# A change to a kernel

A Trainium2 kernel in Tile. Each change is traced through the code before it is run; then its result is given, and at the end why.

## The inputs

From the reference program:

~~~python
D_MODEL = 1024
BATCH = 1
SEQ = 1024
DEPTH = 2
N_MIXERS = 2
N_A_LAYERS = (DEPTH + 1) // 2
N_B_LAYERS = DEPTH // 2
HGRN_EXPAND = 128
HGRN_HEADS = D_MODEL // HGRN_EXPAND
HGRN_HEAD_K = HGRN_EXPAND
HGRN_HEAD_V = D_MODEL // HGRN_HEADS
HGRN_CHUNK = 32
CONV_WIDTH = 31
D_FF = 4 * D_MODEL
DEEPNORM_ALPHA = (2.0 * DEPTH) ** 0.25
DEEPNORM_BETA = (8.0 * DEPTH) ** -0.25
LN_EPS = 1e-5
RMS_EPS = 1e-6
GATE_EPS = 1e-6
kernel_name = "hgrn2_conformer_interleaved_deepnorm"
_drawn_inputs = setup_inputs
def setup_inputs(seed: int = 0) -> dict:
    key = jax.random.key(seed)
    ks = jax.random.split(key, 20)
    D, F, K = D_MODEL, D_FF, CONV_WIDTH
    beta = DEEPNORM_BETA
    def nrm(k, shape, scale):
        return jax.random.normal(k, shape, jnp.float32) * scale
    x = nrm(ks[0], (BATCH, SEQ, D), 1.0)
    ln_mix_g = 1.0 + nrm(ks[1], (DEPTH, D), 0.02)
    ln_mix_b = nrm(ks[2], (DEPTH, D), 0.02)
    ln_ffn_g = 1.0 + nrm(ks[3], (DEPTH, D), 0.02)
    ln_ffn_b = nrm(ks[4], (DEPTH, D), 0.02)
    ffn_w1 = nrm(ks[5], (DEPTH, D, F), D ** -0.5 * beta)
    ffn_w2 = nrm(ks[6], (DEPTH, F, D), F ** -0.5 * beta)
    col_scale = jnp.concatenate([jnp.ones((2 * D,), jnp.float32), jnp.full((D,), beta, jnp.float32),
                                 jnp.ones((D,), jnp.float32)])
    a_w_in = nrm(ks[7], (N_A_LAYERS, D, 4 * D), D ** -0.5) * col_scale
    a_lb_logits = nrm(ks[8], (N_A_LAYERS, D), 0.5)
    a_norm_g = 1.0 + nrm(ks[9], (N_A_LAYERS, D), 0.02)
    a_w_out = nrm(ks[10], (N_A_LAYERS, D, D), D ** -0.5 * beta)
    b_w_pw1 = nrm(ks[11], (N_B_LAYERS, D, 2 * D), D ** -0.5)
    b_b_pw1 = nrm(ks[12], (N_B_LAYERS, 2 * D), 0.02)
    b_w_dw = nrm(ks[13], (N_B_LAYERS, K, D), K ** -0.5)
    b_b_dw = nrm(ks[14], (N_B_LAYERS, D), 0.02)
    b_ln_g = 1.0 + nrm(ks[15], (N_B_LAYERS, D), 0.02)
    b_ln_b = nrm(ks[16], (N_B_LAYERS, D), 0.02)
    b_w_pw2 = nrm(ks[17], (N_B_LAYERS, D, D), D ** -0.5 * beta)
    b_b_pw2 = nrm(ks[18], (N_B_LAYERS, D), 0.02)
    return {"x": x, "ln_mix_g": ln_mix_g, "ln_mix_b": ln_mix_b, "ln_ffn_g": ln_ffn_g, "ln_ffn_b": ln_ffn_b,
            "ffn_w1": ffn_w1, "ffn_w2": ffn_w2,
            "a_w_in": a_w_in, "a_lb_logits": a_lb_logits, "a_norm_g": a_norm_g, "a_w_out": a_w_out,
            "b_w_pw1": b_w_pw1, "b_b_pw1": b_b_pw1, "b_w_dw": b_w_dw, "b_b_dw": b_b_dw,
            "b_ln_g": b_ln_g, "b_ln_b": b_ln_b, "b_w_pw2": b_w_pw2, "b_b_pw2": b_b_pw2}
def setup_inputs(seed=0):
    import zlib
    import numpy as np
    out = dict(_drawn_inputs(seed))
    spreads = {}
    factors = {'a_norm_g': 8.0,
     'b_b_pw1': 8.0,
     'b_b_dw': 7.133,
     'b_ln_g': 8.0,
     'b_ln_b': 8.0,
     'b_b_pw2': 4.16}
    for name, (base, spread) in spreads.items():
        noise = np.random.default_rng([zlib.crc32(name.encode()), seed]).standard_normal(out[name].shape)
        drawn = base * np.exp(spread * noise) if base else spread * noise
        out[name] = __import__('jax').numpy.asarray(drawn.astype(out[name].dtype))
    for name, factor in factors.items():
        out[name] = (out[name] * factor).astype(out[name].dtype)
    return out
~~~

## The kernel

This version passes the check below. Parts that the changes do not touch are left out, as marked.

~~~python
from contextlib import ExitStack
from math import prod
import concourse.bass as bass
import concourse.tile as tile
from concourse import mybir
from concourse.masks import make_identity
F32 = mybir.dt.float32
F32R = mybir.dt.float32r
I32 = mybir.dt.int32
AF = mybir.ActivationFunctionType
ALU = mybir.AluOpType
PSUM = bass.MemoryType.PSUM
P = 128
D = 1024
S = 1024
KB = D // P
H = 8
HT = 512
NTB = HT // P
TAPS = 31
PAD = TAPS - 1
NFC = 8
ALPHA = 4.0 ** 0.25
LN_EPS = 1e-5
RMS_EPS = 1e-6
GATE_EPS = 1e-6
QSCALE = 2.0**-30
NRM, LB, BPW1, BDW, CLG, CLB, TAP = 0, 8, 16, 32, 40, 48, 56
NPAR = TAP + KB * TAPS
KBYTES = 220
PAIRS = [("q", 0), ("q", 1), ("q", 2), ("q", 3), ("g", 0), ("q", 4), ("q", 5), ("q", 6), ("g", 1), ("q", 7), ("g", 2), ("g", 3)]
NPOOL = 12
SEQ = "P00 P01 P02 P03 P04 P05 P06 P07 P10 P11 P12 P13 N0 P14 F0 P15 S0 P16 P17 UA0 UA1 UA2 UA3 UA4 N1 UA5 F1 UA6 S1 UA7 UB0 UB1 UB2 UB3 UB4 UB5 UB6 UB7"
ORDER = (1, 2, 6, 5, 7, 3, 4)
class Ring:
    def __init__(self, views):
        self.views, self.at = list(views), 0
    def __call__(self):
        self.at += 1
        return self.views[(self.at - 1) % len(self.views)]
class Slots:
    def __init__(self, nc, vector, slots, raws=None, spare=None, rate=0, when=()):
        self.nc, self.vector, self.slots, self.raws = nc, vector, slots, raws
        self.queue, self.todo, self.behind = [], [], []
        self.spare, self.rate, self.when, self.made = spare, rate, when, 0
    def plan(self, aps):
        self.todo.extend(aps)
    def split(self, slot, raw, c=slice(None)):
        self.nc.scalar.copy(out=slot[:, 0, c], in_=raw[:, c])
        self.vector.tensor_tensor(out=slot[:, 1, c], in0=raw[:, c], in1=slot[:, 0, c].bitcast(F32), op=ALU.subtract)
    def load(self, pieces=1):
        src, slot = self.todo.pop(0), self.slots()
# ... lines 53 to 68 left out
    def count(self, slot):
        if self.spare:
            self.made += 1
            if self.made in self.when and self.made * self.rate // 8 > (self.made - 1) * self.rate // 8:
                self.spare(slot[:, 1, :1].bitcast(F32))
    def ahead(self, n):
        while self.todo and len(self.queue) < n:
            for _ in self.load():
                pass
    def take(self, n=1):
        self.ahead(n)
        got, self.queue = self.queue[:n], self.queue[n:]
        return got
class Forms(Slots):
    def __init__(self, nc, vector, slots, raws, sums, spare=None, rate=0, when=()):
        super().__init__(nc, vector, slots, raws, spare, rate, when)
        self.sums = sums
    def form(self, raw):
        slot = self.slots()
        self.split(slot, raw)
        self.queue.append(slot)
        self.count(slot)
    def add(self, x, y, out=None):
        out = self.sums() if out is None else out
        self.vector.tensor_tensor(out=out, in0=x, in1=y, op=ALU.add)
        return out
# ... lines 95 to 115 left out
    def ahead(self, n):
        while self.todo and len(self.queue) < n:
            units = self.todo[0]
            if isinstance(units[0], tuple):
                units = self.todo[0] = [self.unit(*u) for u in units]
            if all([next(u, units) is None for u in units]):
                continue
            self.todo.pop(0)
class Clocked:
    def __init__(self, engine, clock, cost):
        self.engine, self.clock, self.cost = engine, clock, cost
    def __getattr__(self, name):
        op = getattr(self.engine, name)
        def timed(*args, **kw):
            self.clock[0] += self.cost(name, args, kw)
            return op(*args, **kw)
        return timed
WAIT = object()
class Background:
    def __init__(self):
        self.jobs, self.pooled, self.chores = [], [], []
        self.pe, self.dve, self.pool, self.margin, self.hold = [0.0], [0.0], [0.0], 0.0, False
    def pump(self):
        now = self.pe[0] - self.margin
        while True:
            busy = False
            for jobs, clock in ((self.pooled, self.pool), (self.jobs, self.dve)):
                if jobs and clock[0] < now and not (self.hold and clock is self.pool):
                    busy |= self.step(jobs)
            if not busy:
                break
        for clock in (self.pool, self.dve):
            clock[0] = max(clock[0], now)
    @staticmethod
    def step(jobs):
        at = next(jobs[0], jobs)
        if at is jobs:
            jobs.pop(0)
        return at is not WAIT
    def flush(self, job):
        for jobs in (self.pooled, self.jobs):
            while job in jobs:
                self.step(jobs)
    def chore(self):
        if self.chores:
            self.chores.pop(0)()
    def done(self):
        while self.chores:
            self.chore()
def columns(ap):
    return prod(ap.shape[1:])
def vector_cost(name, args, kw):
    return 0.13 + columns(kw["out"] if "out" in kw else args[0]) / 900 if name != "bn_stats" else 0.65
def pool_cost(name, args, kw):
    return 0.1 + columns(kw["out"] if "out" in kw else args[0]) / 410
def tensor_cost(name, args, kw):
    return 0.013 + columns(args[0]) / 2390 if name == "matmul" else 0.112
def body(ctx, tc, d, out):
    nc = tc.nc
    cst = ctx.enter_context(tc.tile_pool(name="cst", bufs=1))
    stat = ctx.enter_context(tc.tile_pool(name="stat", bufs=4))
    dram = ctx.enter_context(tc.tile_pool(name="dram", bufs=1, space=bass.MemoryType.DRAM))
    space = ctx.enter_context(tc.tile_pool(name="space", bufs=1)).ring(KBYTES * 1024)
    banks = ctx.enter_context(tc.tile_pool(name="ps", bufs=1, space=PSUM)).tile([P, 8, HT], F32, name="ps")
    edge = [0]
    def view(kb, shape, dt=F32, name="t"):
        at, top = int(kb * 1024), KBYTES * 1024
        if at < edge[0]:
            if edge[0] < top:
                space.tile([P, (top - edge[0]) // 4], F32, name="gap")
            edge[0] = 0
        if at > edge[0]:
            space.tile([P, (at - edge[0]) // 4], F32, name="gap")
        edge[0] = at + (prod(shape) + 7) // 8 * 32
        return space.tile([P, *shape], dt, name=name)
    def ring(kbs, shape, name, dt=F32):
        return Ring([view(kb, shape, dt, name) for kb in kbs])
    def run(kb, n, size):
        return [kb + i * size for i in range(n)]
    def slots(kbs, name):
        return ring(kbs, (2, 1024), name, F32R)
    def raws(kbs, name="raw"):
        return ring(kbs, (1024,), name)
    def bank(ids):
        return Ring([banks[:, i] for i in ids])
    class Room:
        def __init__(self, parts, want):
            self.rings = {}
            parts = [list(p) for p in parts]
            for name, (shape, n, *dt) in sorted(want.items(), key=lambda w: -prod(w[1][0])):
                kb, at = (prod(shape) + 7) // 8 / 32, []
                for _ in range(n):
                    part = next(p for p in parts if p[1] - p[0] >= kb)
                    at.append(part[0])
                    part[0] += kb
                self.rings[name] = ring(at, shape, name, *dt)
        def __call__(self, name):
            return self.rings[name]()
# ... lines 214 to 218 left out
    def acc():
        return rings["mm"]()
    def aux():
        return rings["aux"]().rearrange("p (a b) -> p a b", a=NTB)
    def product(ps, parts, start=True):
        n = len(parts)
        for i, ((lh, ll), (rh, rl)) in enumerate(parts):
            tensor.matmul(ps, lh, rh, start=start and i == 0, stop=False, skip_group_check=not start)
            tensor.matmul(ps, lh, rl, start=False, stop=False, skip_group_check=not start)
            tensor.matmul(ps, ll, rh, start=False, stop=i == n - 1, skip_group_check=not start)
        bg.chore()
        bg.pump()
    def products(pss, lists):
        n = len(lists[0])
        for i in range(n):
            for ps, parts in zip(pss, lists):
                (lh, ll), (rh, rl) = parts[i]
                tensor.matmul(ps, lh, rh, start=i == 0, stop=False)
                tensor.matmul(ps, lh, rl, start=False, stop=False)
                tensor.matmul(ps, ll, rh, start=False, stop=i == n - 1)
    def two(t, *rest):
        return t[(slice(None), 0) + rest], t[(slice(None), 1) + rest]
    def narrow(w, xt):
        return [(two(w, slice(k * P, (k + 1) * P)), two(xt, k)) for k in range(KB)]
    def wide(xt, t, ws):
        return [(two(xt, k, slice(t * P, (t + 1) * P)), two(ws[k // 2], slice((k % 2) * HT, (k % 2 + 1) * HT))) for k in range(KB)]
    def half_x(kb, name):
        return view(kb, (2, KB, HT), F32R, name)
    order = ExitStack()
    order.enter_context(tc.manual_schedule(engines={getattr(mybir.EngineType, e) for e in ("PE", "Pool", "SP", "DVE", "Activation")}))
    par = cst.tile([P, NPAR], F32, name="par")
    ident = cst.tile([P, P], F32, name="ident")
    wide_t, rows = (HT,), (NTB, P)
    XF, VS, VO = {}, {}, {}
    x00, x10, x01, x11, t6 = [view(kb, (4, HT), F32, "xr") for kb in run(112, 5, 8)]
    a0, a1, a2, a3, s5 = [view(kb, (2, 1024), F32, "vr") for kb in run(152, 5, 8)]
    vd = [[dram.tile([P, NTB, HT], F32, name=f"vd{m}{n}") for n in range(2)] for m in range(2)]
    ticks, waiting = [0], []
    def later(n, job):
        if n:
            waiting.append((ticks[0] + n, job))
        else:
            job()
    def tick(n=1):
        for _ in range(n):
            ticks[0] += 1
            for at, job in [w for w in waiting if w[0] <= ticks[0]]:
                waiting.remove((at, job))
                job()
    sums = {}
    def block_sums(name, layer, c, after=None, gap=0):
        t = sums[name, layer, c] = dram.tile([4, P, 1024], F32, name=f"sum_{name}{layer}{c}")
        v, w = t.rearrange("a p n -> p a n"), d[name][layer, c].rearrange("a p n -> p a n")
        queue = nc.sync if after is not None else nc.gpsimd
        if after is not None:
            nc.sync.dma_start(out=t[0:4:2, 0, 0:1], in_=after)
        queue.dma_start(out=v[:, 0:2], in_=w[:, 0:4:2])
        later(gap // 2, lambda: queue.dma_start(out=v[:, 2:4], in_=w[:, 0:2]))
        parts = [lambda: nc.gpsimd.dma_start(out=v[:, 0:2], in_=w[:, 2:4], accum_op=ALU.add)]
        for i in (2, 3):
            parts.append(lambda i=i: nc.gpsimd.dma_start(out=v[:, i], in_=v[:, i - 1], accum_op=ALU.add, max_dma_last_dim=4096))
        for i, part in enumerate(parts):
            later((i + 1) * gap, part)
    to_sum = [(*of, c) for of in (("w2", 0), ("w2", 1)) for c in range(NFC)]
    def form(name, layer, c, i):
        w, t = d[name][layer, c], sums[name, layer, c]
        return {1: w[0], 2: w[1], 6: t[2], 5: t[1], 7: t[0], 3: t[3], 4: w[3]}[i]
    def cut(hi, lo, raw):
        nc.scalar.copy(out=hi, in_=raw)
        vector.tensor_tensor(out=lo, in0=raw, in1=hi.bitcast(F32), op=ALU.subtract)
    def form_x(i):
        XF[i] = view({1: 0, 2: 16, 6: 32, 5: 48, 7: 64, 3: 80, 4: 96}[i], (2, 4, HT), F32R, f"xf{i}")
    def form_v(i):
        at = {1: (80, 88), 2: (96, 104), 5: (192, 200), 6: (208, 80), 7: (192, 200), 3: (208, 184), 4: (192, 200)}[i]
        VS[i] = [view(kb, (2, 1024), F32R, "vw") for kb in at]
    def outs_v(i):
        VO[i] = [view({1: 64, 6: 144, 5: 112, 4: 136}[i] + 2 * t, wide_t, F32, "vo") for t in range(NTB)]
    def cut_x(i, raw, ks=range(4)):
        if i not in XF:
            form_x(i)
        for k in ks:
            cut(XF[i][:, 0, k], XF[i][:, 1, k], raw[:, k])
    def cut_v(i, raw):
        form_v(i)
        for j in range(2):
            cut(VS[i][j][:, 0], VS[i][j][:, 1], raw[:, j])
    def load_x(raw, n, k0):
        for k in (0, 2):
            nc.sync.dma_start(out=raw[:, k : k + 2], in_=d["xT"][n, :, k0 + k : k0 + k + 2, :])
    def load_v(raw, m, i0):
        for j in range(2):
            nc.sync.dma_start(out=raw[:, j], in_=d["wv"][2 * m + i0 // 2, j])
    def v_form(i):
        return [[(two(XF[i], k, slice(t * P, (t + 1) * P)), two(VS[i][k // 2], slice((k % 2) * HT, (k % 2 + 1) * HT))) for k in range(4)] for t in range(NTB)]
    def v_out(i, t):
        ps = banks[:, 4 + t] if i in (2, 5, 3) else banks[:, t]
        o = VO[{1: 1, 2: 1, 6: 6, 3: 6, 5: 5, 7: 5, 4: 4}[i]][t]
        if i in (1, 6, 5):
            nc.scalar.copy(out=o, in_=ps)
            return
        if i == 4:
            nc.scalar.activation(o, ps, AF.Copy, scale=-1.0)
        elif i == 7:
            vector.scalar_tensor_tensor(out=o, in0=o, scalar=-1.0, in1=ps, op0=ALU.mult, op1=ALU.subtract)
# ... lines 323 to 325 left out
        nc.sync.dma_start(out=vd[m][n][:, t, :], in_=o)
    def v_products(i, jobs=()):
        for t, parts in enumerate(v_form(i)):
            product(banks[:, 4 + t] if i in (2, 5, 3) else banks[:, t], parts, i in (1, 2, 5))
            v_out(i, t)
            if t < len(jobs):
                jobs[t]()
            tick(4)
    for k in range(4):
        nc.sync.dma_start(out=x00[:, k], in_=d["xT"][0, :, k, :])
        nc.sync.dma_start(out=a0[:, k // 2, (k % 2) * HT : (k % 2 + 1) * HT], in_=d["wv"][0, k // 2, :, (k % 2) * HT : (k % 2 + 1) * HT])
    load_x(x10, 0, 4)
    load_v(a1, 0, 2)
    form_x(1)
# ... lines 340 to 350 left out
    nc.sync.dma_start(out=par, in_=d["par"])
    make_identity(nc, ident)
    nhalf = cst.tile([P, 8], F32, name="nhalf")
    nc.gpsimd.memset(nhalf, -0.5)
    qs = cst.tile([P, 1], F32, name="qs")
    nc.gpsimd.memset(qs, QSCALE)
    def power_m_half(dst, src, n):
        nc.gpsimd.tensor_tensor(out=dst, in0=src, in1=nhalf[:, :n], op=ALU.pow)
    def add_v(out, x, y):
        for j in range(2):
            vector.tensor_tensor(out=out[:, j], in0=x[:, j], in1=y[:, j], op=ALU.add)
    def diff(out, x, y, ks):
        for k in ks:
            vector.tensor_tensor(out=out[:, k], in0=x[:, k], in1=y[:, k], op=ALU.subtract)
    def minus(out, x, y, ks):
        for k in ks:
            vector.scalar_tensor_tensor(out=out[:, k], in0=x[:, k], scalar=-1.0, in1=y[:, k], op0=ALU.mult, op1=ALU.subtract)
    cut_x(2, x10)
    cut_v(2, a1)
    diff(x00, x00, x01, (0,))
    for k in range(4):
        if k < 3:
            diff(x00, x00, x01, (k + 1,))
        cut_x(5, x00, (k,))
    add_v(s5, a2, a3)
    for t in range(NTB):
        v_out(1, t)
    cut_v(5, s5)
    def x6(*ks):
        minus(t6, x00, x11, ks)
        cut_x(6, t6, ks)
    def x7(*ks):
        diff(x01, x11, x01, ks)
        cut_x(7, x01, ks)
    def x4(*ks):
        minus(x10, t6, x10, ks)
        cut_x(4, x10, ks)
    v_products(2, [lambda: x6(0, 1), lambda: x6(2, 3), lambda: add_v(s5, s5, a0), lambda: cut_v(6, s5)])
    outs_v(5)
    lg = par[:, LB : LB + H]
    sm = cst.tile([P, 4, H], F32, name="sm")
    lb, oml, nrm = cst.tile([P, H], F32, name="lb"), cst.tile([P, H], F32, name="oml"), cst.tile([P, H], F32, name="nrm")
    def bounds():
        vector.tensor_tensor(out=sm[:, 0], in0=lg, in1=lg, op=ALU.subtract)
        nc.scalar.activation(sm[:, 1], sm[:, 0], AF.Exp)
        vector.reciprocal(sm[:, 2], sm[:, 1])
        vector.tensor_tensor(out=sm[:, 3], in0=sm[:, 1], in1=sm[:, 2], op=ALU.mult)
        vector.tensor_tensor(out=lb, in0=sm[:, 3], in1=sm[:, 3], op=ALU.subtract)
        vector.tensor_scalar(out=oml, in0=lb, scalar1=-1.0, scalar2=1.0, op0=ALU.mult, op1=ALU.add)
        vector.tensor_scalar(out=nrm, in0=par[:, NRM : NRM + H], scalar1=1.0 / QSCALE, scalar2=None, op0=ALU.mult)
    v_products(5, [lambda: x7(0, 1), lambda: x7(2, 3), lambda: add_v(a2, a2, a0), lambda: add_v(a1, a1, s5)])
    cut_v(7, a2)
    x4(0, 1, 2, 3)
    outs_v(6)
    v_products(6, [bounds])
    v_products(7, [lambda: cut_x(3, x11, (0, 1)), lambda: cut_x(3, x11, (2, 3)), lambda: cut_v(3, a1)])
    outs_v(4)
    od = [[dram.tile([P, HT], F32, name=f"od{h}{n}") for n in range(2)] for h in range(H)]
    zd = [dram.tile([P, H, HT], F32, name=f"zd{n}") for n in range(2)]
    fs = ring((152, 156, 128, 132), (2, HT), "fs", F32R)
    free = [view(kb, wide_t, F32, "pr") for kb in run(112, 5, 2)]
    total = view(122, wide_t, F32, "total")
    made, blocks_of, at_block, at_form = [], {}, [0], [0]
    def load_block():
        p, b = divmod(at_block[0], 4)
        if p < len(PAIRS) and free:
            at_block[0] += 1
            raw = blocks_of[p, b] = free.pop(0)
            nc.sync.dma_start(out=raw, in_=d["wp"][p, b])
    def make_form(wait=1):
        p, i = divmod(at_form[0], 7)
        if p == len(PAIRS):
            return
        at_form[0] += 1
        i, b, s = ORDER[i], [blocks_of.get((p, k)) for k in range(4)], fs()
        hi, lo = s[:, 0], s[:, 1]
        made.append(s)
        def plus(out, x, y):
            vector.tensor_tensor(out=out, in0=x, in1=y, op=ALU.add)
# ... lines 430 to 435 left out
        def low():
            vector.tensor_tensor(out=lo, in0=raw, in1=hi.bitcast(F32), op=ALU.subtract)
            if i == 2:
                plus(b[0], b[0], b[2])
            if i in (5, 7, 3, 4):
                free.append(raw)
                load_block()
        def high():
            nc.scalar.copy(out=hi, in_=raw)
            later(wait, low)
        later(wait if i in (6, 5) else 0, high)
    level_ps, out_ps = (banks[:, k : k + 2].rearrange("p k (a b) -> p (k a) b", b=P) for k in (3, 5))
    state_ps = banks[:, 7].rearrange("p (a b) -> p a b", b=P)
    qk, gates, vts = {}, {}, {}
    def mul(o, a, b):
        vector.tensor_tensor(out=o, in0=a, in1=b, op=ALU.mult)
    def cutout(t, at, dims):
        return bass.AP(tensor=t.tensor, offset=t.offset + at, ap=[t.ap[0], *dims])
    def load_values(i, at=None):
        h, half = divmod(i, 2)
        vts[i] = vs() if at is None else at
        nc.sync.dma_start(out=vts[i], in_=vd[h // 4][half][:, :, h % 4 * P : (h % 4 + 1) * P])
    def recurrence(h):
        B = qk[h]
        Q, K = B[:, 0], B[:, 1]
        n2 = 2 * HT
        F, T = p1("f"), p1("T")
        totals = {1: F}
        at = 0
        for n in (2, 4, 8, 16, 32, 64, 128):
            totals[n] = T[:, at : at + n2 // n]
            at += n2 // n
        def total(n):
            t = totals[n].rearrange("p (b s) -> p s b", s=2)
            mul(totals[2 * n], t[:, 0], t[:, 1])
        def scale(n):
            nb = n2 // (2 * n)
            o = cutout(Q, n, [[n2 - n, 2], [2 * n, nb], [1, n]])
            mul(o, o, cutout(totals[n], 0, [[1, 2], [2, nb], [0, n]]))
        def levels(a, b):
            for s in range(0, n2, P):
                tensor.matmul(level_ps[:, s // P, :], a[:, s : s + P], b[:, s : s + P], start=True, stop=True)
        def put(i):
            vector.copy_predicated(A, mask[:, i : i + 1, :].to_broadcast([P, 2 * NTB, P]).bitcast(I32), level_ps)
        vector.tensor_scalar(out=F, in0=K, scalar1=GATE_EPS, scalar2=None, op0=ALU.max)
        mul(Q, Q, F)
        total(1)
        later(1, lambda: nc.scalar.activation(K, K, AF.Identity, bias=qs, scale=-QSCALE))
        yield
        scale(1)
        yield
        total(2)
        scale(2)
        yield
        rt, kd = p1("rt"), p1("kd")
        total(4)
        vector.reciprocal(rt, totals[4])
        yield
        other, mine = [[n2 - 4, 2], [8, P], [1, 4]], [[n2 + 4, 2], [8, P], [1, 4]]
        nc.scalar.copy(out=cutout(kd, 4, other), in_=cutout(B, 4, other))
        mul(cutout(kd, 0, mine), cutout(B, 0, mine), cutout(rt, 0, [[1, 2], [2, P], [0, 4]]))
        yield
        scale(4)
        total(8)
        yield
        levels(K, Q)
        total(16)
        later(1, lambda: (scale(8), put(1)))
        yield
        levels(kd[:, 1], kd[:, 0])
        total(32)
        later(1, lambda: put(0))
        yield
        if h == H - 1:
            load_values(2 * h, F[:, :HT].rearrange("p (a b) -> p a b", a=NTB))
        levels(K, Q)
        total(64)
        later(1, lambda: scale(16))
        yield
        for n in (32, 64):
            for s in range(0, n2, 2 * n):
                c, r = divmod(s, P)
                tensor.matmul(level_ps[r : r + n, c, r + n : r + 2 * n], K[:, s : s + n], Q[:, s + n : s + 2 * n], start=True, stop=True)
            if n == 32:
                later(1, lambda: scale(32))
                yield
        dec = p1("dec")
        later(1, lambda: (scale(64), put(2), vector.tensor_copy(out=dec, in_=totals[P])))
        yield
        nk = 2 * NTB - 1
        for c in range(nk):
            tensor.transpose(level_ps[:, c, :], K[:, c * P : (c + 1) * P], ident)
        kt = p1("kt")
        later(1, lambda: nc.scalar.copy(out=kt[:, :nk], in_=level_ps[:, :nk]))
        if h == H - 1:
            load_values(2 * h + 1, F[:, HT:].rearrange("p (a b) -> p a b", a=NTB))
        yield
        o, on = F.rearrange("p (a b) -> p a b", b=P), kt.rearrange("p a b -> p (a b)")
        ready, states = set(), [None]
        def settle(half):
            ss = stat.tile([P, 2, 4], F32, tag="ss", name="ss")
            cs = range(half * NTB, half * NTB + NTB)
            for c in cs:
                nc.scalar.activation(o[:, c], out_ps[:, c, :], AF.Square, scale=1.0 / QSCALE, accum_out=ss[:, 0, c % NTB : c % NTB + 1])
            nc.gpsimd.tensor_scalar(out=ss[:, 1], in0=ss[:, 0], scalar1=1.0 / P, scalar2=RMS_EPS, op0=ALU.mult, op1=ALU.add)
            power_m_half(ss[:, 0], ss[:, 1], 4)
            def rest():
                for c in cs:
                    nc.scalar.activation(o[:, c], out_ps[:, c, :], AF.Copy, scale=ss[:, 0, c % NTB : c % NTB + 1])
                ready.add(half)
            later(3, rest)
        def give(half):
            while half not in ready:
                tick()
            part, cs = slice(half * HT, (half + 1) * HT), slice(half * NTB, half * NTB + NTB)
            for c in range(half * NTB, half * NTB + NTB):
                tensor.transpose(out_ps[:, c, :], o[:, c], ident)
            def end():
                nc.scalar.activation(on[:, part], out_ps[:, cs].rearrange("p a b -> p (a b)"), AF.Copy, scale=nrm[:, h : h + 1])
                if h == H - 1:
                    lastly[half] = on[:, part]
                    done[h, half] = ticks[0]
                else:
                    later(2, store)
            def store():
                nc.sync.dma_start(out=od[h][half], in_=on[:, part])
                done[h, half] = ticks[0]
            later(1, end)
        def values(c):
            return vts[2 * h + c // NTB][:, c % NTB]
        def outer(cs):
            for c in cs:
                tensor.matmul(state_ps[:, c % NTB], kt[:, c, :], values(c), start=True, stop=True)
        def chain(cs):
            for c in cs:
                new = p1("state")
                if c == 0:
                    vector.tensor_copy(out=new, in_=state_ps[:, 0])
                else:
                    vector.scalar_tensor_tensor(out=new, in0=states[c], scalar=dec[:, c : c + 1], in1=state_ps[:, c % NTB], op0=ALU.mult, op1=ALU.add)
                states.append(new)
        def attend(cs):
            for c in cs:
                tensor.matmul(out_ps[:, c, :], A[:, c, :], values(c), start=True, stop=c == 0)
                if c:
                    tensor.matmul(out_ps[:, c, :], Q[:, c * P : (c + 1) * P], states[c], start=False, stop=True)
        outer(range(NTB))
        later(1, lambda: chain(range(NTB)))
        yield
        attend(range(NTB))
        outer(range(NTB, nk))
        later(1, lambda: (chain(range(NTB, nk)), settle(0)))
        yield
        attend(range(NTB, 2 * NTB))
        later(1, lambda: settle(1))
        if h < H - 2:
            for half in range(2):
# ... lines 593 to 597 left out
    lastly, done, stored = {}, {}, {}
    recs, active, pace, alone = [], [], [0.0, 0.0], [False]
    LAG = 9
    def take():
        at = owners["at"] % 4
        owners["at"] += 1
        assert owners.get(at) not in gates, owners[at]
        owners[at] = None
        return p1("t"), at
    owners = {"at": 0}
    def silu(out, t, then):
        sg = p1("sq")
        nc.scalar.activation(sg, t, AF.Sigmoid)
        later(2, lambda: (mul(out, t, sg), then()))
    def evacuate(p, i, st, ps):
        kind, j = PAIRS[p]
        m, n = {2: (0, 0), 7: (1, 1), 3: (0, 1)}.get(i, (1, 0))
        def gate(t, at):
            def then():
                gates[2 * j + m, n] = t
                owners[at] = (2 * j + m, n)
            return then
        if i in (1, 6, 5):
            st[i] = take()
            nc.scalar.copy(out=st[i][0], in_=ps)
            return
        if kind == "q" and j not in qk:
            qk[j] = p1("qk")
        part = slice(n * HT, (n + 1) * HT)
        def gated_key(src, scale):
            K = qk[j][:, 1, part]
            nc.scalar.activation(K, src, AF.Sigmoid, scale=scale)
            nc.scalar.activation(K, K, AF.Identity, bias=lb[:, j : j + 1], scale=oml[:, j : j + 1])
        if i == 4:
            if kind == "q":
# ... lines 633 to 635 left out
            sg = p1("sq")
            nc.scalar.activation(sg, ps, AF.Sigmoid, scale=-1.0)
            later(2, lambda: (vector.scalar_tensor_tensor(out=t, in0=ps, scalar=-1.0, in1=sg, op0=ALU.mult, op1=ALU.mult), gate(t, at)()))
            return
        t, at = st[{2: 1, 7: 5, 3: 6}[i]]
# ... lines 641 to 644 left out
        if kind == "g":
            later(1, lambda: silu(t, t, gate(t, at)))
        elif m == 0:
            later(1, lambda: silu(qk[j][:, 0, part], t, lambda: None))
        else:
            later(1, lambda: gated_key(t, 1.0))
    turn_of = {"z": 0, "a": 1, "b": 2}
    def pair_product(p, i, f, st):
        ps = banks[:, st["banks"]["a" if i == 2 else "b" if i in (5, 3) else "z"]]
        for k in range(4):
            (lh, ll), (rh, rl) = two(f, slice(k * P, (k + 1) * P)), two(XF[i], k)
            group = {"skip_group_check": i not in (1, 2, 5)}
            tensor.matmul(ps, lh, rh, start=i in (1, 2, 5) and k == 0, stop=False, **group)
            tensor.matmul(ps, lh, rl, start=False, stop=False, **group)
            tensor.matmul(ps, ll, rh, start=False, stop=k == 3, **group)
            if k == 3:
                later(1, lambda: evacuate(p, i, st, ps))
            slot()
    def step():
        if recs and (not active or len(active) == 1 and LAG <= active[0][2] <= LAG + 1):
            active.append([recs[0], recurrence(recs.pop(0)), 0])
        if not active:
            return False
        if len(active) == 1 and not (active[0][0] == H - 1 and active[0][2] >= LAG):
            alone[0] = not alone[0]
            if alone[0]:
                return True
        one = active[0]
        if len(active) == 2 and active[0][2] - active[1][2] > LAG:
            one = active[1]
        one[2] += 1
        if next(one[1], one) is one:
            active.remove(one)
        return True
    def slot():
        tick()
        gate_turn()
        pace[0] += pace[1]
        if pace[0] >= 1:
            pace[0] = pace[0] - 1 if step() else 0.0
    to_load, loaded, to_gate = [], [], []
    def gate_turn():
        now = ticks[0]
        if to_load and len(loaded) < 2 and done.get(to_load[0], now) <= now - 7:
            at = to_load.pop(0)
            u = p1("u")
            nc.sync.dma_start(out=u, in_=od[at[0]][at[1]])
            loaded.append((at, u, now))
        if loaded and loaded[0][0] in gates and loaded[0][2] <= now - 9:
            (h, half), u, _ = loaded.pop(0)
            g = gates.pop((h, half))
            mul(g, u, g)
            def store():
                nc.sync.dma_start(out=zd[half][:, h, :], in_=g)
                stored[h, half] = ticks[0]
            later(2, store)
    oT, ws = [None, None], [[None] * 4, [None] * 4]
    def part_in(hi, lo, src):
        nc.scalar.copy(out=hi, in_=src)
        later(2, lambda: vector.tensor_tensor(out=lo, in0=src, in1=hi.bitcast(F32), op=ALU.subtract))
    staged = {}
    def fetch(n, kb):
        for i in range(4):
            staged[n, i] = view(kb + 4 * i, (1024,), F32, "raw")
            nc.sync.dma_start(out=staged[n, i], in_=d["wout"][n, i])
    def split_w(n, i, kb):
        ws[n][i] = view(kb, (2, 1024), F32R, "w")
        part_in(ws[n][i][:, 0], ws[n][i][:, 1], staged[n, i])
    def heads_in(half, a, b, kb):
        staged[half] = staged.get(half) or [view(kb + 4 * i, (2, HT), F32, "back") for i in range(3)]
        for h in range(a, b, 2):
            assert all(stored[k, half] <= ticks[0] - 4 for k in (h, h + 1))
            nc.sync.dma_start(out=staged[half][h // 2], in_=zd[half][:, h : h + 2, :])
    def split_heads(half, h):
        oT[half] = oT[half] or [half_x(32 * half, "oT")]
        o = oT[half][0]
        part_in(o[:, 0, h : h + 2], o[:, 1, h : h + 2], staged[half][h // 2])
    sixth = {}
    def bring(half):
        assert not loaded and not to_load and done[H - 2, half] <= ticks[0] - 4
        sixth[half] = p1("u")
        nc.sync.dma_start(out=sixth[half], in_=od[H - 2][half])
    def last_in(h, half, u):
        g = gates.pop((h, half))
        mul(u, u, g)
        later(1, lambda: part_in(oT[half][0][:, 0, h], oT[half][0][:, 1, h], u))
    def seam():
        plan = [
# ... lines 733 to 741 left out
        for n, job in plan:
            later(n, job)
    for _ in range(5):
        load_block()
    v_products(3, [lambda: cut_v(4, a3), make_form, make_form])
    v_products(4, [make_form])
    fs.views.append(view(160, (2, HT), F32R, "fs"))
    two_t, chunks = (2 * HT,), (2 * NTB, P)
    p1 = Room(
        ((144, 152), (164, 172), (136, 144), (172, KBYTES)),
        {
            "qk": ((2, 2 * HT), 3), "kd": ((2, 2 * HT), 1), "at": (chunks, 1), "f": (two_t, 1), "T": (two_t, 1), "kt": (chunks, 1), "t": (wide_t, 4),
            "sq": (wide_t, 2), "u": (wide_t, 2), "mask": ((3, P), 1), "rt": ((2 * P,), 1), "state": ((P,), 8), "dec": ((2 * NTB,), 2),
        },
    )
    vs = ring((124, 126), rows, "v")
    mask = p1("mask")
    A = p1("at")
    nc.sync.dma_start(out=mask, in_=d["mask"])
    nc.gpsimd.memset(A, 0.0)
    for i in range(2):
        load_values(i)
    make_form()
    tick(4)
    for p, (kind, j) in enumerate(PAIRS):
        st = {"banks": dict(turn_of)}
        turn_of = {"z": turn_of["a"], "a": turn_of["b"], "b": turn_of["z"]}
        pace[1] = 0.0 if p == 0 else 0.54 if p < 3 else 0.5
        if kind == "g" and p < len(PAIRS) - 1:
            to_load += [(2 * j, 0), (2 * j + 1, 1), (2 * j, 1), (2 * j + 1, 0)]
        if p == len(PAIRS) - 1:
            seam()
        for i in ORDER:
            if kind == "q" and i == 2:
                while any(a[0] <= j - 3 for a in active) or recs and recs[0] <= j - 3:
                    tick()
                    step()
            pair_product(p, i, made.pop(0), st)
            make_form()
            if (7 * p + ORDER.index(i)) % 6 == 1 and len(to_sum) > 4:
                block_sums(*to_sum.pop(0), gap=12)
        if kind == "q":
            later(4, lambda j=j: recs.append(j))
    early_out = ((0, 0), (1, 0), (2, 0))
    for k in range(KB):
        for (t, n), ps in zip(early_out, (banks[:, i] for i in range(3))):
            (lh, ll), (rh, rl) = wide(oT[0][0], t, ws[n])[k]
            tensor.matmul(ps, lh, rh, start=k == 0, stop=False)
            tensor.matmul(ps, lh, rl, start=False, stop=False)
            tensor.matmul(ps, ll, rh, start=False, stop=k == KB - 1)
            slot()
    while step():
        tick()
    tick(100)
    assert not waiting and not loaded and not to_load and not gates, (waiting, gates)
    order.close()
    oT = [o[0] for o in oT]
    def split(hi, lo, ps, scale=None):
        if scale is None:
            nc.scalar.copy(out=hi, in_=ps)
            vector.tensor_tensor(out=lo, in0=ps, in1=hi.bitcast(F32), op=ALU.subtract)
        else:
            nc.scalar.activation(hi, ps, AF.Copy, scale=scale)
            vector.scalar_tensor_tensor(out=lo, in0=ps, scalar=scale, in1=hi.bitcast(F32), op0=ALU.mult, op1=ALU.subtract)
    def vec(kb, name, layer):
        t = view(kb, (D,), F32, name)
        nc.sync.dma_start(out=t, in_=d[name][layer].partition_broadcast(P))
        return t
    def gain(kb, name, layer):
        return vec(kb, f"{name}_g", layer), vec(kb + 4, f"{name}_b", layer)
    def half_stats(bs, yt, j):
        vector.bn_stats(bs[:, j], yt[:, j * HT : (j + 1) * HT])
    def rstd_of(bs):
        mv = stat.tile([P, 5], F32, tag="mv", name="mv")
        vector.bn_aggr(mv[:, 0:2], bs)
        vector.tensor_scalar(out=mv[:, 2:3], in0=mv[:, 1:2], scalar1=LN_EPS, scalar2=None, op0=ALU.add)
        power_m_half(mv[:, 3:4], mv[:, 2:3], 1)
        return mv
    def moments(yt):
        bs = stat.tile([P, 2, 6], F32, tag="bs", name="bs")
        for j in range(2):
            half_stats(bs, yt, j)
        mv = rstd_of(bs)
        return mv[:, 0:1], mv[:, 3:4]
    def act_norm(yt, g, b, junk, behind=None):
        if behind is not None:
            nc.gpsimd.tensor_copy(out=junk[:, :1], in_=behind)
        m = stat.tile([P, 5], F32, tag="mv", name="mv")
        nc.scalar.activation(junk, yt, AF.Copy, accum_out=m[:, 0:1])
        vector.tensor_scalar(out=m[:, 1:2], in0=m[:, 0:1], scalar1=-1.0 / D, scalar2=None, op0=ALU.mult)
        nc.scalar.activation(junk, yt, AF.Square, bias=m[:, 1:2], accum_out=m[:, 2:3])
        vector.tensor_scalar(out=m[:, 3:4], in0=m[:, 2:3], scalar1=1.0 / D, scalar2=LN_EPS, op0=ALU.mult, op1=ALU.add)
        power_m_half(m[:, 4:5], m[:, 3:4], 1)
        vector.scalar_tensor_tensor(out=yt, in0=yt, scalar=m[:, 1:2], in1=g, op0=ALU.add, op1=ALU.mult)
        vector.scalar_tensor_tensor(out=yt, in0=yt, scalar=m[:, 4:5], in1=b, op0=ALU.mult, op1=ALU.add)
    def norm(yt, g, b):
        mu, rs = moments(yt)
        vector.scalar_tensor_tensor(out=yt, in0=yt, scalar=mu, in1=g, op0=ALU.subtract, op1=ALU.mult)
        vector.scalar_tensor_tensor(out=yt, in0=yt, scalar=rs, in1=b, op0=ALU.mult, op1=ALU.add)
    def turn(yt, xt, t, k0, nk):
        for k in range(0, nk, 4):
            pt = aux()
            for j in range(4):
                tensor.transpose(pt[:, j, :], yt[:, (k0 + k + j) * P : (k0 + k + j + 1) * P], ident)
            split(xt[:, 0, k : k + 4, t * P : (t + 1) * P], xt[:, 1, k : k + 4, t * P : (t + 1) * P], pt)
    def keep(half, t, src):
        nc.sync.dma_start(out=kept[half][t], in_=src)
    kept = [dram.tile([NTB, P, D], F32, name=f"kept{h}") for h in range(2)]
    hf = [[{i: dram.tile([P, 1024], F32, name=f"hf{l}_{c}_{i}") for i in ORDER} for c in range(NFC)] for l in range(2)]
    ha = [dram.tile([P, 2048], F32, name=f"ha{c}") for c in range(NFC)]
    ready = {}
    ahead = [("wpw1", (j, i)) for j in range(KB) for i in (1, 0)] + [("wpw2", (n, k)) for n in range(2) for k in range(4)] + [("w1", (i,)) for i in range(13)]
    def blocks(name, layer, c):
        return [d[name][layer, c, q] for q in range(4)]
    def forms_of(x, out, only=(5, 6, 7, 4)):
        t = {i: out(i) for i in only}
        if 5 in only:
            vector.tensor_tensor(out=t[5], in0=x[0][0], in1=x[0][1], op=ALU.subtract)
            vector.scalar_tensor_tensor(out=t[6], in0=t[5], scalar=-1.0, in1=x[1][1], op0=ALU.mult, op1=ALU.subtract)
        if 7 in only:
            vector.tensor_tensor(out=t[7], in0=x[1][1], in1=x[0][1], op=ALU.subtract)
        if 4 in only:
            vector.scalar_tensor_tensor(out=t[4], in0=t[6], scalar=-1.0, in1=x[1][0], op0=ALU.mult, op1=ALU.subtract)
        return t
# ... lines 866 to 880 left out
    def x1_form(t, i, src=None, k=0):
        turn(tt[t][i] if src is None else src, xf[i], t, k, 4)
    def x1_block(half, t):
        norm(y[half][:, t, :], g, b)
        if half == 0:
            bg.chores += [lambda: x1_form(t, 1, y[0][:, t, :]), lambda: x1_form(t, 2, y[0][:, t, :], 4)]
            return
        tt[t] = forms_of(yb[t], lambda i: (t4s if i == 4 else ts)(), (5, 6, 4))
        keep(0, t, y[0][:, t, :])
        if t < NTB - 1:
            bg.chores += [lambda: x1_form(t, 6), lambda: x1_form(t, 5)]
    for half in range(2):
        for t, n in early_out + ((0, 1), (1, 1), (3, 0), (2, 1), (3, 1)) if half == 0 else [(t, n) for t in range(NTB) for n in range(2)]:
            ps = acc()
            if half or (t, n) not in early_out:
                product(ps, wide(oT[half], t, ws[n]))
            yv = y[half][:, t, n * HT : (n + 1) * HT]
            vector.scalar_tensor_tensor(out=yv, in0=yv, scalar=ALPHA, in1=ps, op0=ALU.mult, op1=ALU.add)
            if n == 1:
                if half == 1 and t == 0:
                    early[0].ahead(1)
                x1_block(half, t)
                if half == 0 and t:
                    bg.chore()
    for e in early[1:]:
        e.ahead(2)
    def store(layer, c, i, q, src):
        dst = hf[layer][c][i].rearrange("p (q h n) -> p q h n", q=2, h=2)
        nc.sync.dma_start(out=dst if q is None else dst[:, q], in_=src)
    class Up:
        def __init__(self):
            self.zs, self.ws = bank((0, 1, 2, 5)), bank((6, 7))
            self.c = ring(run(56, 4, 2), wide_t, "c")
            self.hr = ring(run(168, 2, 8), (2, 2, HT), "hr")
            self.t = ring(run(184, 4, 2), (2, 256), "ht")
            self.of = {}
        def put(self, hr, m, n, t, src, scale):
            nc.scalar.activation(t, src, AF.Relu, scale=scale)
            nc.scalar.activation(hr[:, m, n], t, AF.Square)
        def settle(self, c):
            for q in range(2):
                self.first(self.of[c], q)
        def first(self, u, q):
            u["h", q] = self.hr()
            self.put(u["h", q], 0, 0, u[1, q], u[1, q], 1.0)
# ... lines 926 to 959 left out
        mine = hr if half == 0 else hr[:, :, 1]
# ... lines 961 to 979 left out
    def plan_down(layer, fw, fh):
        fw.plan([form("w2", layer, c, i) for i in ORDER for c in range(NFC)])
        fh.plan([hf[layer][c][i] for i in ORDER for c in range(NFC)])
    def down_all(y, fw, fh, after, then=None, first=None):
        z, w = [banks[:, gi] for gi in range(4)], [banks[:, 4 + gi] for gi in range(4)]
        place = {1: (0, 0, ALU.add), 2: (0, 0, ALU.add), 6: (0, 1, ALU.add), 5: (1, 1, ALU.subtract), 7: (1, 1, ALU.subtract)}
        place.update({3: (0, 1, ALU.add), 4: (1, 0, ALU.subtract)})
        def one(gi, i, f, h, start=False):
            half, tb = divmod(gi, 2)
            def tok(q):
                return slice(q * HT + half * 256 + tb * P, q * HT + half * 256 + (tb + 1) * P)
            parts = [(two(hp, tok(q)), two(fp, slice(q * HT, (q + 1) * HT))) for fp, hp in zip(f, h) for q in range(2)]
            product((w if i in (2, 5, 3) else z)[gi], parts, start)
        def into(gi, i):
            half, tb = divmod(gi, 2)
            m, n, op = place[i]
            yv, ps = y[half][:, n * 2 + tb, m * HT : (m + 1) * HT], (w if i in (2, 5, 3) else z)[gi]
            if i in (1, 6, 5, 4):
                vector.scalar_tensor_tensor(out=yv, in0=yv, scalar=ALPHA, in1=ps, op0=ALU.mult, op1=op)
            else:
                vector.tensor_tensor(out=yv, in0=yv, in1=ps, op=op)
# ... lines 1001 to 1032 left out
    def spare(after):
        if not hold:
            return
        slot, raw = hold
        now = stat.tile([P, 2, 4], F32, tag="ss", name="ss")[:, 0, :1]
        nc.vector.tensor_copy(out=now, in_=after)
        if staged:
# ... lines 1040 to 1042 left out
            ready[key] = tuple(dram.tile([P, 1024], F32, name=f"ready{len(ready)}_{i}") for i in range(2))
# ... lines 1044 to 1054 left out
    def x1_late(t):
        turn(y[1][:, t, :], xf[3], t, 4, 4)
        tt[t].update(forms_of(yb[t], lambda i: t7s(), (7,)))
        x1_form(t, 7)
        keep(1, t, y[1][:, t, :])
# ... lines 1060 to 1086 left out
    def residual(after):
        for half in range(2):
            for t in range(NTB):
                nc.gpsimd.tensor_copy(out=y[half][:, t, :1], in_=after)
                nc.sync.dma_start(out=y[half][:, t, :], in_=kept[half][t])
    xa, xb = half_x(64, "xa"), half_x(112, "xb")
    x2T, sT, x3T = [xa, xb], [xa, xb], [xa, None]
    def to_conv(half, t):
        def normed():
            if half == 0 and t % 2:
                norm(y[half][:, t, :], g, b)
            else:
                act_norm(y[half][:, t, :], g, b, (wa if half else fw).raws(), x2T[0][:, 1, KB - 1, 2 * P - 1 : 2 * P].bitcast(F32) if half else None)
            keep(half, t, y[half][:, t, :])
        if half == 0:
            normed()
        else:
            bg.chores.append(normed)
        bg.chores.append(lambda: turn(y[half][:, t, :], x2T[half], t, 0, KB))
    wa = Slots(nc, vector, slots([192, 200, 208, 96, 104, 176], "wa"), raws(run(20, 3, 4)))
    steps = [(w[:-1], int(w[-1])) for w in SEQ.split()]
    def plan_conv():
        for op, i in steps:
            if op in ("P0", "P1"):
                wa.plan([ready["wpw1", (i, 1)], ready["wpw1", (i, 0)]])
            elif op == "S":
                wa.plan([ready["wpw2", (n, k)] for n in range(2) for k in range(4)])
            elif op[0] == "U":
                wa.plan([ready.get(("w1", (4 * i + j,)) if op == "UA" else None, d["w1"][4 * i + j]) for j in range(4)])
        wa.ahead(2)
# ... lines 1117 to 1150 left out
    def tap(j, i):
        return par[:, TAP + j * TAPS + i : TAP + j * TAPS + i + 1]
# ... lines 1153 to 1167 left out
    def convolve(half, j, u, sums, other):
# ... lines 1169 to 1184 left out
        def back():
            pt = aux()
            for t in range(NTB):
                tensor.transpose(pt[:, t, :], cb[:, t * P : (t + 1) * P], ident)
            nc.scalar.copy(out=ct[half][:, :, j * P : (j + 1) * P], in_=pt)
            turned[0] += 1
            if j % 4 == 3:
                if j == 3:
                    cs[half] = stat.tile([P, NTB, 2, 6], F32, tag="cs", name="cs", bufs=1)
                for t in range(NTB):
                    half_stats(cs[half][:, t], ct[half][:, t, :], j // 4)
        late.append(back)
    def normalise(half):
# ... lines 1198 to 1201 left out
        mv = stat.tile([P, NTB, 5], F32, tag="mv4", name="mv", bufs=2)
# ... lines 1203 to 1219 left out
    def finish(half):
        st = sT[half]
        def one(j):
            pt = rings["aux"]()
            for t in range(NTB):
# ... lines 1225 to 1245 left out
        def back(t):
            turn(y[:, t, :], xt, t, 0, KB)
# ... lines 1248 to 1297 left out
        def end():
            for n in range(2):
                c = slice(n * HT, (n + 1) * HT)
                vector.scalar_tensor_tensor(out=yt[:, c], in0=yt[:, c], scalar=mu, in1=g[:, c], op0=ALU.subtract, op1=ALU.mult)
                vector.scalar_tensor_tensor(out=yt[:, c], in0=yt[:, c], scalar=rs, in1=b[:, c], op0=ALU.mult, op1=ALU.add)
                nc.sync.dma_start(out=out[r0 : r0 + P, c], in_=yt[:, c])
# ... lines 1304 to 1312 left out
    def cols(m, n):
        return m.reshape(KB, P, n, P).transpose(2, 1, 0, 3)
    def wide(m):
        return m.reshape(4, 2, P, 2, HT).transpose(3, 0, 2, 1, 4)
# ... lines 1317 to 1328 left out
    def chan(v):
        return v.reshape(-1, P).T
# ... lines 1331 to 1347 left out
def kernel(**inputs):
# ... lines 1349 to 1352 left out
    for name, a in _layout(inputs).items():
        arrays[f"in_{name}_dram"] = a
        aps[name] = nc.dram_tensor(f"in_{name}_dram", a.shape, mybir.dt.from_np(a.dtype), kind="ExternalInput").ap()
    out = nc.dram_tensor("out_0_dram", (S, D), F32, kind="ExternalOutput").ap()
# ... lines 1357 to 1361 left out
~~~

## The check

Each version is built for the chip and then run in the instruction-level simulator with its race detector on. The run must end, and the outputs must be finite and agree with the reference within bounds. A version can fail by a data race, a semaphore race, a deadlock, NaN or inf, wrong values, a read of memory that it has not written, or a refusal by the build. The simulator fills memory that was never written with NaN and refuses most reads of bytes that still belong to an earlier tile. Tile gives a tile its slot at its first write; tiles of one tag take their slots in the order in which the code first writes them, while other ready work may be reordered; a deadlock over slots is found when the kernel is built.

## Change 1, to the kernel above

~~~diff
--- before.py
+++ after.py
@@ -400,9 +400,8 @@
         vector.tensor_scalar(out=nrm, in0=par[:, NRM : NRM + H], scalar1=1.0 / QSCALE, scalar2=None, op0=ALU.mult)
     v_products(5, [lambda: x7(0, 1), lambda: x7(2, 3), lambda: add_v(a2, a2, a0), lambda: add_v(a1, a1, s5)])
     cut_v(7, a2)
-    x4(0, 1, 2, 3)
     outs_v(6)
-    v_products(6, [bounds])
+    v_products(6, [lambda: x4(0, 1), lambda: x4(2, 3), bounds])
     v_products(7, [lambda: cut_x(3, x11, (0, 1)), lambda: cut_x(3, x11, (2, 3)), lambda: cut_v(3, a1)])
     outs_v(4)
     od = [[dram.tile([P, HT], F32, name=f"od{h}{n}") for n in range(2)] for h in range(H)]
@@ -488,14 +487,14 @@
         scale(2)
         yield
         rt, kd = p1("rt"), p1("kd")
+        other, mine = [[n2 - 4, 2], [8, P], [1, 4]], [[n2 + 4, 2], [8, P], [1, 4]]
         total(4)
         vector.reciprocal(rt, totals[4])
-        yield
-        other, mine = [[n2 - 4, 2], [8, P], [1, 4]], [[n2 + 4, 2], [8, P], [1, 4]]
         nc.scalar.copy(out=cutout(kd, 4, other), in_=cutout(B, 4, other))
+        yield
         mul(cutout(kd, 0, mine), cutout(B, 0, mine), cutout(rt, 0, [[1, 2], [2, P], [0, 4]]))
-        yield
         scale(4)
+        yield
         total(8)
         yield
         levels(K, Q)
@@ -524,9 +523,9 @@
         yield
         nk = 2 * NTB - 1
         for c in range(nk):
-            tensor.transpose(level_ps[:, c, :], K[:, c * P : (c + 1) * P], ident)
+            tensor.transpose(out_ps[:, c, :], K[:, c * P : (c + 1) * P], ident)
         kt = p1("kt")
-        later(1, lambda: nc.scalar.copy(out=kt[:, :nk], in_=level_ps[:, :nk]))
+        later(1, lambda: nc.scalar.copy(out=kt[:, :nk], in_=out_ps[:, :nk]))
         if h == H - 1:
             load_values(2 * h + 1, F[:, HT:].rearrange("p (a b) -> p a b", a=NTB))
         yield
@@ -665,16 +664,15 @@
             active.append([recs[0], recurrence(recs.pop(0)), 0])
         if not active:
             return False
-        if len(active) == 1 and not (active[0][0] == H - 1 and active[0][2] >= LAG):
+        if not (len(active) == 1 and active[0][0] == H - 1 and active[0][2] >= LAG):
             alone[0] = not alone[0]
             if alone[0]:
                 return True
-        one = active[0]
-        if len(active) == 2 and active[0][2] - active[1][2] > LAG:
-            one = active[1]
-        one[2] += 1
-        if next(one[1], one) is one:
-            active.remove(one)
+        for one in list(active):
+            one[2] += 1
+            print('STEP',one[0],one[2],ticks[0])
+            if next(one[1], one) is one:
+                active.remove(one)
         return True
     def slot():
         tick()
@@ -766,7 +764,8 @@
     for p, (kind, j) in enumerate(PAIRS):
         st = {"banks": dict(turn_of)}
         turn_of = {"z": turn_of["a"], "a": turn_of["b"], "b": turn_of["z"]}
-        pace[1] = 0.0 if p == 0 else 0.54 if p < 3 else 0.5
+        print('PAIR',p,ticks[0])
+        pace[1] = 0.0 if p == 0 else 0.6 if p < 3 else 0.5
         if kind == "g" and p < len(PAIRS) - 1:
             to_load += [(2 * j, 0), (2 * j + 1, 1), (2 * j, 1), (2 * j + 1, 0)]
         if p == len(PAIRS) - 1:
~~~

### Trace

1. The hunks in diff order.
 - `x4(0, 1, 2, 3)` is split into two jobs inside `v_products(6, ...)`, and `bounds` becomes the third job. It touches `x10`, `t6`, `XF[4]`, `sm`, `lb`, `oml`, `nrm`.
 - In `recurrence`, the ACT copy into `kd` moves one yield earlier, and `scale(4)` moves into the step that holds the `kd` multiply.
 - The K transposes and the `kt` copy move from `level_ps` (banks 3, 4) to `out_ps` (banks 5, 6).
 - `step()` advances every active recurrence in one effective call, and every second call is skipped unless only the last head is active and it has reached step `LAG`. A print is added.
 - The pace for p = 1, 2 goes from 0.54 to 0.6. Another print is added.

2. Split of `x4`. `minus(x10, t6, x10, ks)` reads `t6`, last written by `x6` during `v_products(2)`. `cut_x(4, x10, ks)` creates `XF[4]` on its first call only (`if i not in XF`). `x10` was last read by `cut_x(2, x10)`. Form 4 is read first in `v_products(4)`, after forms 7 and 3. Could the later `XF[4]` view at 96..112 upset the `space` order? Between the old and new places lie `outs_v(6)` at 144..152 and then the form-6 products.
 `view` at 144 followed by a view at 96 means `at < edge[0]`. The code then fills a gap to the top and restarts, so addresses hold; the next view, from `outs_v(4)` at 136, is above 112 and gets a gap.
 The earlier tenant at 96..104 is `VS[2]`, last read by `v_products(2)`. No view that overlaps 96..112 is made between. The four blocks are cut in jobs 0 and 1, and all precede their reader.

3. `bounds` as job 2 of four writes `lb`, `oml`, `nrm` long before `gated_key` reads `lb`. The `par` DMA precedes it. Closed.

4. `kd` order. With n2 = 1024, `other` starts at B offset 4 with steps 1020, 8, 1: odd 4-blocks of Q and even 4-blocks of K. `scale(4)` multiplies exactly those positions, so the copy must precede it. It does: step 4 has the copy, step 5 has the multiply and `scale(4)`. `mine` (Q even, K odd) is untouched by `scale(4)`, so doing the multiply first is harmless. `rt` is 256 wide, as `totals[4]` is. The yield count before `levels(K, Q)` stays six, so step 7 is still the first level product.

5. Transposes in `out_ps`. Step 12 of head h writes chunks 0..6 (four in bank 5, three in bank 6), `later(1)` copies them to `kt`, and step 14 starts `attend` with `start=True`. Can the copy fall after `attend`? Effective calls are at least a tick apart even in `while step(): tick()`, and step 13 lies between, so program order is transpose, copy, attend, and Tile adds the waits. The Trainium skill's PSUM page says a `first_mm` matmul clears bits over the bank and quadrants. Each chunk's start matmul, except that of chunk 0, which has no second matmul, is followed at once by its single accumulating one, so bits left by the transposes do not matter. ACT reading and PE writing PSUM are legal.

6. Does head h−1 still need `out_ps` then? Head h at step 12 pairs with h−1 at step 21. The end of `recurrence` is partly left out, but the last printed `settle(1)` is at step 15, and head h−1 must end soon after, since a third head needs `len(active) == 1` with the other at 9 or 10. Reads of `out_ps` by `end` follow `give` by one tick. Closed as far as printed lines reach.

7. Lockstep order. Old order: h10, (h+1)1, h11, (h+1)2. New order is the same, but h's `later(1)` jobs now fall after (h+1)'s immediate lines. Pair (10,1): `scale(32)` of h reads T[960:992], while `total(1)` writes T[0:512]. Pair (11,2): `scale(64)` and the `dec` copy read T[992:1016], untouched until (h+1)'s steps 7 and 8. Pair (12,3): `total(2)` writes T[512:768], dead for h. Pair (14,5): `settle(0)` writes F as `o`, and (h+1)'s last use of F is step 2. Pair (16,7): `level_ps` has no reader left from h, since `put(2)` ran after step 11. `kd` and `rt` of h end at step 8, before (h+1)'s step 4. No value is overwritten early.

8. Pacing, because asserts depend on it. Head 0 is available at tick 32. At 0.6 the calls fall at 32, 34, 36, 37, 39, ..., and every second one is effective: step 9 at tick 61. Head 1 is available at 60 and is appended at 62. By tick 84 there are 32 calls, so head 0 is at 16 and head 1 at 7. At 0.5 the next effective call is 88: head 0 at 17.

9. At slot 88 the `a[0] <= j - 3` check runs for q3. If head 0 ends on its 17th resume there is no stall; the exact end is in lines left out. Under that count: head 1 at 9 on slot 92, head 2's first step at 96, head 3's at 132. Head 3 is at step 10 on slot 168. Head 4 becomes available in tick 172, run before the call at 172, where `active[0][2]` is 10 = `LAG + 1`: accepted, with nothing to spare. Then heads 5, 6 start at 208, 244, and head 6 is at 10 when head 7 appears at 284: again accepted at the edge.

10. If the generator takes 18 resumes, the stall loop pulls head 2 to slot 92 and head 3 to 128. Head 3 reaches 11 on slot 168, and head 4 waits for head 3's end. That delay could trip `assert owners.get(at) not in gates` or a check in `heads_in` or `bring`. The printed lines do not settle the count. The 0.6 brings head 0 to step 17 exactly at the slot-88 check, which fits an end there.

11. With the 17 count, under the old code head 7 would start near slot 290, so 284 is earlier. Head 5 ends at 272, well before the first `take` of pair 11 near 312, so `gates` can drain. `seam` is partly left out, and earlier completions only help its `done` and `stored` checks.

12. The prints run in Python while building and emit nothing to the chip.

13. Forecast: values, buffers and banks hold. The riskiest new access is the K transpose into `out_ps`, closed by the `kt` copy being emitted before step 14's `attend` and after the previous head's `end`. The residual risk is a build-time assert if the hidden resume count misses the window of step 9. A pass is the likelier outcome.

Verdict before the run: it passes the check (chance of passing: 63 in 100).

### Result

The version deadlocked.

~~~text
DeadlockException: Deadlock detected!
Tile at_750 (needed by I-779, InstMemset from kernel.py::759) is waiting for a slot of tag 'ring_66_107' of pool 'space' (bufs=1); live tiles on the bytes of that tag's free slots: vr_84.
Tile vo_411 (needed by I-427, InstTensorCopy from kernel.py::317) is waiting for a slot of tag 'ring_66_55' of pool 'space' (bufs=1); live tiles on the bytes of that tag's free slots: xr_80.
If tiles on the same bytes must be live at the same time, give one of them other bytes, for example with offset= or a larger ring window.
  line 1356, in kernel: with tile.TileContext(nc, schedule_with_timeline_sim=True) as tc, ExitStack() as ctx:
~~~

## Trying a fix

The second line of the message is the root. `outs_v(6)` places its outputs at 144 to 152, which are the bytes of `t6`, the last `xr` view. That makes xr_80 `t6` and vo_411 the output of `v_out(6, 0)`. `v_products` calls `v_out` before `jobs[t]`, so the split puts both reads of `t6` in `x4` behind that ACT copy. The copy waits for `t6` to be released, but on DVE `minus` for blocks 2 and 3 follows subtractions that need `cut_x` copies queued behind it on ACT. at_750 waiting on vr_84 (likely `a3`, read by the later `cut_v(4, a3)`) is a consequence. All four `minus` blocks must precede `outs_v(6)`; the cuts read only `x10` and may stay split. No other printed job reads bytes its outputs take.

~~~diff
--- before.py
+++ after.py
@@ -384,5 +384,4 @@
         cut_x(7, x01, ks)
     def x4(*ks):
-        minus(x10, t6, x10, ks)
         cut_x(4, x10, ks)
     v_products(2, [lambda: x6(0, 1), lambda: x6(2, 3), lambda: add_v(s5, s5, a0), lambda: cut_v(6, s5)])
@@ -401,4 +400,5 @@
     v_products(5, [lambda: x7(0, 1), lambda: x7(2, 3), lambda: add_v(a2, a2, a0), lambda: add_v(a1, a1, s5)])
     cut_v(7, a2)
+    minus(x10, t6, x10, range(4))
     outs_v(6)
     v_products(6, [lambda: x4(0, 1), lambda: x4(2, 3), bounds])
~~~

The last read of `t6` now precedes the first write at 144, so the copy waits only for earlier work. The split cuts read `x10`, whose bytes get their next tenants only after form 4 is cut, and `XF[4]` at 96 to 112 meets no output. No space is added. The error arose on leaving the context, so the build-time asserts likely held. Remaining risk lies in the new recurrence order and the left-out end of `recurrence`; a pass is likelier. Chance of passing: 82 in 100.

The patched version passed the check.

The run confirms that the cycle over `t6` is gone; the patched version was not run on a chip. The patch removes the cycle and keeps the cuts of form 4 split, but it gives up spreading the `minus` blocks between products. The try's "must precede `outs_v(6)`" is too strict: `outs_v(6)` only makes views, so preceding `v_out(6, 0)` is enough. By the same rule the four blocks could even follow that copy, if on DVE all of them stood ahead of the first subtraction of form 4's cut; that was not run. No other hunk was tested alone.

## Why change 1 failed

The rule is Tile's: overlapping tiles keep the program order of their first writes, and such a write waits for the last use of every earlier tile on its bytes, whichever part of that tile the use touches. A read traced after that write can therefore close a cycle when each engine keeps its order. Before the change, the whole call `x4(0, 1, 2, 3)` stood ahead of `v_products(6, ...)`, so the last use always came first.

On a chip. The build stops while the instructions are being ordered, so no program exists and nothing reaches a chip.

The trace in hindsight. Step 2 went wrong. It placed `outs_v(6)` at 144..152 and named `t6` as a source of the moved `minus`, but never worked out the address of `t6`. It asked about the `XF[4]` bytes and closed with "all precede their reader", which checks the producers of `XF[4]` and leaves out the release of the source tile. Two printed places show the clash: `run(112, 5, 8)` gives 112, 120, 128, 136, 144 for `x00, x10, x01, x11, t6`, and `v_products` calls `v_out(i, t)` before `jobs[t]()`.

The forecast of step 13 that buffers hold falls with it.

Smaller corrections: step 2 names the wrong next view: after `XF[4]` come `XF[3]` at 80 and `VS[3]` at 208 and 184, made by the jobs of `v_products(7, ...)`, and `outs_v(4)` at 136 then lies below the edge of 192, so the order wraps again; this is harmless. In step 7, the ranges T[992:1008] and T[1008:1016] are rewritten at steps 8 and 9 of the next head, not 7 and 8. Step 3 counts four jobs where the list has three. Step 6 leaves out that `step()` also starts a head when none is active, so the start rule does not prove when head h−1 ends.

The assert risk of steps 9 and 10 did not materialise: the patched version keeps the same pace and lockstep `step()`, and it passed. The run does not show the hidden resume count.

To carry over. When the last read of a hand-placed tile is moved into jobs that run after a write to another view, compute both address ranges, and follow the engine orders between that write and the moved reads.
